# A change to a kernel

A Trainium2 kernel in Tile. Each change is traced through the code before it is run; then its result is given, and at the end why.

## The inputs

From the reference program:

~~~python
D_MODEL = 1024
BATCH = 1
SEQ = 256
DEPTH = 2
F32 = jnp.float32
CHUNK = 64
MIX_HALF = D_MODEL // 2
A_HEADS = 4
A_DK = MIX_HALF // A_HEADS
A_DV = MIX_HALF // A_HEADS
B_HEADS = 4
B_DK = MIX_HALF // (2 * B_HEADS)
B_DV = MIX_HALF // B_HEADS
GLA_LOWRANK = 16
GLA_GATE_NORMALIZER = 16.0
C_HEADS = 4
C_DK = MIX_HALF // (2 * C_HEADS)
C_DV = MIX_HALF // C_HEADS
ROPE_THETA = 10000.0
D_HEADS = 4
D_DK = MIX_HALF // D_HEADS
D_DV = MIX_HALF // D_HEADS
CONV_WIDTH = 3
N_EXPERTS = 16
N_GROUPS = 4
EXPERTS_PER_GROUP = N_EXPERTS // N_GROUPS
TOP_K = 2
D_EXPERT = D_MODEL
DISPATCH_BLOCK = 128
ALPHA = (2.0 * DEPTH) ** 0.25
BETA = (8.0 * DEPTH) ** -0.25
N_AB = (DEPTH + 1) // 2
N_CD = DEPTH // 2
LN_EPS = 1e-5
NORM_EPS = 1e-6
AB_SPLITS = (A_HEADS * A_DK, A_HEADS * A_DK, A_HEADS * A_DK, A_HEADS * A_DV, A_HEADS * A_DV,
             B_HEADS * B_DK, B_HEADS * B_DK, B_HEADS * B_DV, B_HEADS * B_DV, GLA_LOWRANK, GLA_LOWRANK)
AB_VALUE_COLS = (3, 7)
~~~

The reference program's inputs, by name, type and shape:

~~~text
x: float32 [1, 256, 1024]
ab_w_in: float32 [1, 1024, 4128]
ab_b_in: float32 [1, 4128]
hgrn_lb: float32 [3, 512]
gla_gk_up: float32 [1, 2, 16, 256]
gla_gk_b: float32 [1, 2, 256]
hgrn_norm: float32 [1, 512]
gla_norm: float32 [1, 512]
ab_w_out: float32 [1, 1024, 1024]
cd_w_in: float32 [1, 1024, 3600]
cd_b_in: float32 [1, 3600]
mlstm_conv_w: float32 [1, 3, 1024]
mlstm_conv_b: float32 [1, 1024]
mlstm_fgate_b: float32 [1, 2, 4]
ret_norm: float32 [1, 512]
mlstm_norm: float32 [1, 512]
cd_w_out: float32 [1, 1024, 1024]
ln_mix_g: float32 [2, 1024]
ln_mix_b: float32 [2, 1024]
ln_ffn_g: float32 [2, 1024]
ln_ffn_b: float32 [2, 1024]
router_w: float32 [1024, 16]
router_b: float32 [16]
moe_w1: float32 [2, 16, 1024, 1024]
moe_w3: float32 [2, 16, 1024, 1024]
moe_w2: float32 [2, 16, 1024, 1024]
~~~

## The kernel

This version passes the check below. Parts that the changes do not touch are left out, as marked.

~~~python
import math
from contextlib import ExitStack, nullcontext
import numpy as np
import concourse.bass as bass
import concourse.tile as tile
from concourse import mybir
from concourse._compat import with_exitstack
F32 = mybir.dt.float32
F32R = mybir.dt.float32r
BF = mybir.dt.bfloat16
I32 = mybir.dt.int32
AF = mybir.ActivationFunctionType
OP = mybir.AluOpType
AX = mybir.AxisListType.X
ENG = mybir.EngineType
D = 1024
T = 256
NE = 16
ALPHA = 4.0 ** 0.25
LN_EPS = 1e-5
NORM_EPS = 1e-6
NEG = -1e30
RING = 23
WORK = 8
SMALL = 25
WIDE = 8
FIRST = (4, 5)
PLACE = (0, 1, 15, 14, 2, 13, 3, 12, 4, 11, 5, 6, 7, 8, 9, 10)
def _tables():
    a = np.arange(128)
    row, col = a[:, None], a[None, :]
    same = (row // 64) == (col // 64)
# ... lines 33 to 72 left out
    for g, parts in groups.items():
        at = 0
        for n, v in parts.items():
            cols[n] = (g, at, v.shape[1])
            at += v.shape[1]
        arrays[g] = np.concatenate([np.asarray(v, f) for v in parts.values()], 1)
    i = np.arange(256)[None, None, :]
# ... lines 80 to 88 left out
_TAB, _COLS = _tables()
_EXTRA = {f"tab_{n}": v for n, v in _TAB.items()}
def _bcast(ap, n, off=0):
    return bass.AP(tensor=ap.tensor, offset=ap.offset + off, ap=[[0, 128], [1, n]])
@with_exitstack
def tile_trunk(ctx, tc, x, ab_w_in, ab_b_in, hgrn_lb, gla_gk_up, gla_gk_b, hgrn_norm, gla_norm, ab_w_out,
               cd_w_in, cd_b_in, conv_w, conv_b, fgate_b, ret_norm, mlstm_norm, cd_w_out,
               ln_mix_g, ln_mix_b, ln_ffn_g, ln_ffn_b, router_w, router_b, w1, w3, w2, tab_kept, tab_ab, tab_cd, dec, out, stage=99):
    nc = tc.nc
    V, S, G, PE = nc.vector, nc.scalar, nc.gpsimd, nc.tensor
    fx = ctx.enter_context(tc.tile_pool(name="fx", bufs=1))
    rg = ctx.enter_context(tc.tile_pool(name="rg", bufs=RING))
    wk = ctx.enter_context(tc.tile_pool(name="wk", bufs=WORK))
    sm = ctx.enter_context(tc.tile_pool(name="sm", bufs=SMALL))
    wd = ctx.enter_context(tc.tile_pool(name="wd", bufs=WIDE))
    pp = ctx.enter_context(tc.tile_pool(name="pp", bufs=8, space=bass.MemoryType.PSUM))
    cnt = [0]
    def nm(s):
        cnt[0] += 1
        return f"{s}_{cnt[0]}"
    live = []
    def ring(shape, dt=F32, name="r"):
        t = rg.tile([128] + shape, dt, tag="r", name=nm(name))
        live.append(t)
        assert len(live) <= RING, [x_.name for x_ in live]
        return t
    def free(*ts):
        for t in ts:
            n = [i for i, x_ in enumerate(live) if x_ is t]
            assert n, t.name
            live.pop(n[0])
    def work(shape, dt=F32, name="w"):
        return wk.tile(shape, dt, tag="w", name=nm(name))
    def small(shape, dt=F32, name="s"):
        return sm.tile(shape, dt, tag="s", name=nm(name))
    def wide(shape, dt=F32, name="s"):
        return wd.tile(shape, dt, tag="wd", name=nm(name))
    def bank(shape=(128, 512), name="ps"):
        return pp.tile(list(shape), F32, tag="ps", name=nm(name))
    def mm(o, l, r, start, stop):
        return PE.matmul(o, l, r, start=start, stop=stop, skip_group_check=True)
    def load_rows(src, r0, name="w"):
        t = ring([2, 1024], name=name)
        src = src[:, r0:r0 + 256].rearrange("o (k p) f -> p (o k) f", p=128) if len(src.shape) == 3 else \
            src[r0:r0 + 256].rearrange("(k p) f -> p k f", p=128)
        nc.sync.dma_start(t, src)
        return t
    tabs = {"kept": fx.tile([128, _TAB["kept"].shape[1]], F32, name="kept")}
    def c(n):
        g, o, w = _COLS[n]
        return tabs[g][:, o:o + w]
    def ones():
        return c("ones").to_broadcast([128, 128])
    def load_tab(g, src, dt):
        t = ring([_TAB[g].shape[1]], dt, name="tab")
        (nc.sync if dt == F32 else nc.gpsimd).dma_start(t, src)
        tabs[g] = t
    h = ring([2, 1024], name="h")
    nc.sync.dma_start(tabs["kept"], tab_kept)
    for t in range(2):
        nc.sync.dma_start(h[:, t, :], x[0, t * 128:(t + 1) * 128, :])
    ident = c("ident")
    swap = ident.rearrange("p (b c s) -> p c b s", b=2, c=2)
    eps = fx.tile([128, 2], F32, name="eps")
    G.memset(eps[:, 0:1], LN_EPS)
    G.memset(eps[:, 1:2], NORM_EPS)
    bsel = fx.tile([128, 8], F32R, name="bsel")
    V.tensor_copy(bsel, c("bsel"))
    brows = {}
    def bias_rows(src, n):
        brow = brows[0] = work([128, 512], F32R, name="brow")
        G.tensor_scalar(brow.rearrange("p (a b) -> p a b", a=4), ident[:, None, :].to_broadcast([128, 4, 128]), 0.0,
                        None, op0=OP.mult)
        b = work([8, 512], name="b8")
        nc.sync.dma_start(b[:n], src)
        def split_(after=None):
            with tc.issue_after(after.ins) if after else nullcontext():
                V.tensor_copy(brow[0:n], b[:n])
            V.tensor_tensor(brow[32:32 + n], b[:n], brow[0:n].bitcast(F32), op=OP.subtract)
            V.tensor_copy(brow[64:64 + n], brow[0:n])
            V.tensor_copy(brow[96:96 + n], brow[32:32 + n])
        return split_
    lnc = fx.tile([128, 64], F32, name="lnc")
    rows = work([128, 3, 128], name="rows")
    def load_bank_rows(i, srcs, q):
        at = 0
        for ap, k in srcs:
            q.dma_start(rows[at:at + k, i, :], ap)
            at += k
    def bank_cols(i, n):
        ps = bank()
        PE.transpose(ps[:, :n], rows[:n, i, :], ident[:n, :n])
        return ps[:, :n]
    def ln_load():
        load_bank_rows(1, [(a.rearrange("l (r q) -> (l r) q", q=128), 16)
                           for a in (ln_mix_g, ln_mix_b, ln_ffn_g, ln_ffn_b)], G)
    def ln_params():
        V.tensor_copy(lnc, bank_cols(1, 64))
    def ln_cols(ffn, l):
        g, b = 32 * ffn + 8 * l, 32 * ffn + 16 + 8 * l
        return lnc[:, g:g + 8], lnc[:, b:b + 8]
    def split(hi, lo, src, eng=None):
        S.activation(hi, src, AF.Copy)
        return (eng or V).tensor_tensor(lo, src, hi.bitcast(F32), op=OP.subtract)
    def transposed(src, hi, lo, t, blocks):
        ts = slice(t * 128, (t + 1) * 128)
        for b, cols in blocks:
            ps = bank()
            for k in range(4):
                PE.transpose(ps[:, k * 128:(k + 1) * 128], cols[:, k * 128:(k + 1) * 128], ident)
            last = split(hi[:, 4 * b:4 * b + 4, ts], lo[:, 4 * b:4 * b + 4, ts],
                         ps.rearrange("p (k t) -> p k t", k=4))
        return last
    def halves(t):
        return [(b, h[:, t, b * 512:(b + 1) * 512]) for b in range(2)]
    class Proj:
        def __init__(self, src, jobs, xh, xl, ahead, engines):
            self.src, self.jobs, self.xh, self.xl = src, jobs, xh, xl
            self.raw, self.pieces, self.ahead, self.engines = {}, {}, ahead, engines
            self.most, self.reserve = 4, 0
            self.loaded = self.conv = self.held = 0
            self.parts, self.order = [], []
            for j, job in enumerate(jobs):
                small_ = job[1] <= 64
                self.parts += [(j, 0, 8)] if small_ else [(j, 0, 4), (j, 4, 4)]
                self.order += [(j, 0, 8)] if small_ else [(j, k, 2) for k in range(0, 8, 2)]
        def load(self, most, reserve=0):
            while self.loaded < len(self.parts) and self.held < most and len(live) < RING - reserve:
                j, k0, n = self.parts[self.loaded]
                c0, w = self.jobs[j][:2]
                t = ring([n, w], name="wc")
                nc.sync.dma_start(t, self.src[k0 * 128:(k0 + n) * 128, c0:c0 + w].rearrange("(k p) f -> p k f", p=128))
                for k in range(n):
                    self.raw[j, k0 + k] = (t, k, k == n - 1)
                self.loaded += 1
                self.held += 1
        def convert(self, upto):
            while self.conv < min(upto, len(self.order)):
                j, k0, n = self.order[self.conv]
                if (j, k0) not in self.raw:
                    return
                w = self.jobs[j][1]
                pc = ring([2, n, w], F32R, name="pc")
                t, k, last = [self.raw.pop((j, k0 + i)) for i in range(n)][-1]
                src = t[:, k + 1 - n:k + 1, :]
                split(pc[:, 0], pc[:, 1], src, *self.engines(self.conv))
                self.pieces[j, k0] = pc
                self.conv += 1
# ... lines 237 to 240 left out
        def run(self):
            ps = None
            for i, (j, k0, n) in enumerate(self.order):
                c0, w, mode, done = self.jobs[j]
                if k0 == 0:
# ... lines 246 to 275 left out
    def drain(g):
        for _ in g:
            pass
    class Mix:
        def __init__(self):
            self.side, self.rate, self.acc = [], 0.0, 0.0
        def add(self, gen):
            self.side.append(gen)
        def soon(self, gen):
            self.side.insert(0, gen)
        def step(self):
            while self.side:
                try:
                    next(self.side[0])
                    return True
                except StopIteration:
                    self.side.pop(0)
            return False
        def run(self, main):
            for _ in main:
                self.acc += self.rate
                while self.acc >= 1.0:
                    self.acc -= 1.0
                    if not self.step():
                        self.acc = 0.0
        def finish(self):
            while self.step():
                pass
    def rsqrt(dst, src, scale, ecol, w):
        y = small([128, 16], name="rs_y")[:, :w]
        S.activation(y, src, AF.Ln, scale=scale, bias=eps[:, ecol:ecol + 1])
        S.activation(y, y, AF.Exp, scale=-0.5)
        v = small([128, 16], name="rs_v")[:, :w]
        V.tensor_scalar(v, src, scale, eps[:, ecol:ecol + 1], op0=OP.mult, op1=OP.add)
        u = small([128, 16], name="rs_u")[:, :w]
        V.tensor_tensor(u, y, y, op=OP.mult)
        V.tensor_tensor(u, u, v, op=OP.mult)
        V.tensor_scalar(u, u, -0.5, 1.5, op0=OP.mult, op1=OP.add)
        return V.tensor_tensor(dst, u, y, op=OP.mult)
    def moments(ys):
        st = small([128, 12], name="bst")
        for q in range(2):
            V.bn_stats(st[:, q * 6:q * 6 + 6], ys[q])
        mv = small([128, 2], name="bmv")
        V.bn_aggr(mv, st)
        return mv
    def normalise(ys, t):
        mv = moments(ys)
        rs, nm_ = small([128, 1], name="lrs"), small([128, 1], name="lnm")
        rsqrt(rs, mv[:, 1:2], 1.0, 0, 1)
        V.scalar_tensor_tensor(nm_, mv[:, 0:1], -1.0, rs, op0=OP.mult, op1=OP.mult)
        S.activation(h[:, t, 512:1024], ys[1], AF.Identity, bias=nm_, scale=rs)
        V.tensor_scalar(h[:, t, 0:512], ys[0], rs, nm_, op0=OP.mult, op1=OP.add)
# ... lines 329 to 337 left out
        def gained(t):
            for hf in range(2):
                with tc.issue_after(last.ins):
                    V.scalar_tensor_tensor(hs[t][hf], zs[t][hf], mv[:, t, 0:1], gb[hf][0], op0=OP.subtract, op1=OP.mult)
# ... lines 342 to 353 left out
    def ln_rows(ffn, l, tiles=None):
        gb = tiles or [[work([128, 512], name="lnb") for _ in range(2)] for _ in range(2)]
        for hf in range(2):
            for o, a in zip(gb[hf], ((ln_mix_g, ln_mix_b), (ln_ffn_g, ln_ffn_b))[ffn]):
                nc.sync.dma_start(o, _bcast(a, 512, l * 1024 + hf * 512))
        return gb
    def gain_bias(eng, t, gb, to=None):
        to = h if to is None else to
        for hf in range(2):
            cs = slice(hf * 512, hf * 512 + 512)
            eng.tensor_tensor(to[:, t, cs], h[:, t, cs], gb[hf][0], op=OP.mult)
            eng.tensor_tensor(to[:, t, cs], to[:, t, cs], gb[hf][1], op=OP.add)
    def preload_after(ins, tables="natural_log_exp_and_others"):
        with tc.issue_after(ins.ins):
            S.preload_act_table_set(tables)
    def head_scale(os_):
        ss = small([128, 2, 4], name="ss")
        for t in range(2):
            sq = work([128, 512], name="sq")
            S.activation(sq, os_[t], AF.Square)
            V.tensor_reduce(ss[:, t, :], sq.rearrange("p (h d) -> p h d", h=4), axis=AX, op=OP.add)
        r = small([128, 8], name="hr")
        rsqrt(r, ss.rearrange("p t h -> p (t h)"), 1.0 / 128, 1, 8)
        return r
    def head_apply(os_, r, gate):
        for t in range(2):
            for i in range(4):
                sl = slice(i * 128, (i + 1) * 128)
                V.scalar_tensor_tensor(gate(t)[:, sl], os_[t][:, sl], r[:, 4 * t + i:4 * t + i + 1], gate(t)[:, sl],
                                       op0=OP.mult, op1=OP.mult)
    def head_norm(os_, gate):
        head_apply(os_, head_scale(os_), gate)
    class OutProj:
        def __init__(self, w_t, ks):
            self.w, self.ks, self.pcs, self.ys = w_t, ks, {}, None
        def conv(self, i):
            k = self.ks[i]
            pc = ring([2, 1024], F32R, name="po")
            split(pc[:, 0], pc[:, 1], self.w[k // 2][:, k % 2, :], G if k % 2 else V)
            if k % 2:
                free(self.w[k // 2])
            self.pcs[i] = pc
        def mms(self, i, t, halves_=(0, 1)):
            k = self.ks[i]
            ts = slice(t * 128, t * 128 + 128)
            a, b = self.mh[:, k, ts], self.ml[:, k, ts]
            for hf in halves_:
                o, cs = self.ys[t][hf], slice(hf * 512, hf * 512 + 512)
                mm(o, a, self.pcs[i][:, 0, cs], i == 0, False)
                mm(o, a, self.pcs[i][:, 1, cs], False, False)
                mm(o, b, self.pcs[i][:, 0, cs], False, i == 7)
        def first(self):
            self.ys = [[bank(), bank()] for _ in range(2)]
            for i in range(4):
                for t in range(2):
                    self.mms(i, t)
                    yield
                free(self.pcs.pop(i))
                self.conv(i + 4)
        def second(self, t, hf):
            for i in range(4, 8):
                self.mms(i, t, (hf,))
    def mixer_ab(front, fill):
# ... lines 417 to 423 left out
        bcols = fx.tile([128, 8], F32, name="bcols")
# ... lines 425 to 432 left out
        def ev_f(d):
            def f(ps):
                for t in range(2):
                    z = work([128, 512], name="fz")
                    S.activation(z, ps[t], AF.Sigmoid)
                    V.tensor_tensor(z, z, olb, op=OP.mult)
                    V.tensor_tensor(fA[:, d, t, :], z, lbv, op=OP.add)
                    G.tensor_scalar(kA[:, d, t, :], fA[:, d, t, :], -1.0, 1.0, op0=OP.mult, op1=OP.add)
            return f
        def ev_qa(ps):
            for m in range(4):
                S.activation(qT[:, m, :], ps[m // 2][:, (m % 2) * 256:(m % 2) * 256 + 256], AF.Silu,
                             bias=bcols[:, m:m + 1])
        def ev_r(ps):
            S.activation(rT[0:32], ps[0][:32, :256], AF.Identity, bias=rbias)
            mix.soon(decays_b())
# ... lines 449 to 463 left out
        def ev_v(sl):
            def f(ps):
                for t in range(2):
                    S.activation(vAB[:, t, sl], ps[t], AF.Copy)
            return f
        def gate(ps, sl):
            for t in range(2):
                st["sig"] = S.activation(mixed[:, t, sl], ps[t], AF.Silu)
                G.tensor_tensor(mixed[:, t, sl], mixed[:, t, sl], gains[:, sl], op=OP.mult)
        def ev_ga(ps):
            gate(ps, slice(0, 512))
            pj.ahead, pj.most = 2, 2
            mix.add(scan_a())
            mix.add(setup_next())
            mix.rate = 1.3
        def ev_gb(ps):
            gate(ps, slice(512, 1024))
            preload_after(st["sig"])
            free(misc)
        def ev_qkb(ps):
            for m in range(2):
                V.tensor_scalar(qT[:, 4 + m, :], ps[0][:, m * 256:m * 256 + 256], bcols[:, 4 + m:5 + m], 0.125,
                                op0=OP.add, op1=OP.mult)
            for m in range(2):
                S.activation(kB[:, 1, m, :], ps[1][:, m * 256:m * 256 + 256], AF.Identity, bias=bcols[:, 6 + m:7 + m])
            mix.soon(turn_kb())
        def turn_kb():
            for _ in range(1):
                yield
            for t in range(2):
                pt = bank()
                for m in range(2):
                    PE.transpose(pt[:, m * 128:m * 128 + 128], kB[:, 1, m, t * 128:t * 128 + 128], ident)
                S.activation(kB[:, 0, t, :], pt[:, :256], AF.Copy)
        def ev_vb(ps):
            ev_v(slice(512, 1024))(ps)
            mix.add(scan_b())
# ... lines 501 to 511 left out
        def am(d):
            return c("af") if d == 0 else c("ab")
        def um(d):
            return c("uf") if d == 0 else c("ub")
        def mask(d, r):
            return c("mf" if d == 0 else "mb").bitcast(I32)[r, None, None, r].to_broadcast([64, 2, 2, 64])
        HALF = (slice(0, 64), slice(64, 128))
        CH = ((0, 1, 2), (3, 2, 1))
        def after(d, n):
            t, q = divmod(CH[d][n] + 1 - 2 * d, 2)
            return t, HALF[q]
        def scan_a():
# ... lines 524 to 538 left out
            U = {}
            def s0(d):
                for t in range(2):
                    ps = bank()
                    for n in range(2):
                        mm(ps, um(d), lfA[n][:, d, t, :], n == 0, n == 1)
                    e = work([128, 512], name="e4")
                    S.activation(e, ps, AF.Exp)
                    V.tensor_tensor(kst[:, d, t, :], kA[:, d, t, :], e, op=OP.mult)
# ... lines 548 to 637 left out
        def scan_b():
# ... lines 639 to 643 left out
            U = {}
            def s0(d):
                ps = bank((128, 2, 256))
                for t in range(2):
                    for n in range(2):
                        mm(ps[:, t], um(d), lfB[:, n, t, d * 256:d * 256 + 256], n == 0 and t == 0, n == 1)
                e = work([128, 2, 256], name="e4")
                S.activation(e, ps, AF.Exp, scale=1.0 / 16)
                V.tensor_tensor(kst[d], kB[:, 0], e, op=OP.mult)
# ... lines 653 to 763 left out
        def setup_next():
            moe_setup()
            ln_params()
            yield
            yield from fold_router()
            fc.setup()
            yield
        def engines(i):
            return (G if i % 4 == 3 else V,)
# ... lines 773 to 800 left out
    class Follow:
        def __init__(self, src, pj, fill, order):
            self.src, self.pj, self.fill, self.w = src, pj, fill, []
            self.order = order
            self.op = OutProj(self.w, [order[0] + i for i in range(4)] + [order[1] + i for i in range(4)])
        def load(self, reserve):
            if self.pj.loaded < len(self.pj.parts):
                return
            while len(self.w) < 4 and len(live) < RING - reserve:
                self.w.append(load_rows(self.src, len(self.w) * 256))
            if len(self.w) == 4:
                self.fill(reserve)
        def convert(self):
            for i in range(4):
                self.op.conv(i)
                yield
# ... lines 817 to 823 left out
        cs = [slice(128 * k, 128 * k + 512) for k in order]
# ... lines 825 to 846 left out
    CD_JOBS = [(2560, 512, "tok"), (3584, 16, "feat"), (1536, 512, "feat"), (2048, 512, "feat"), (0, 512, "tok"),
               (512, 512, "tok"), (3072, 512, "tok"), (1024, 512, "tok")]
    class FrontCD:
        def __init__(self):
            self.on = False
            self.cols, self.gcol = fx.tile([128, 40], F32, name="cdcols"), fx.tile([16, 1], F32, name="cdg")
            self.fgb = fx.tile([128, 2, 4], F32, name="fgb")
        def load(self):
            G.dma_start(self.gcol, cd_b_in[0, 3584:3600].rearrange("(p o) -> p o", o=1))
            G.dma_start(self.fgb, _bcast(fgate_b, 8).rearrange("p (d h) -> p d h", d=2))
            load_bank_rows(2, [(cd_b_in[0, 1536:2560].rearrange("(r q) -> r q", q=128), 8),
                               (conv_w[0].rearrange("w (r q) -> (w r) q", q=128), 24),
                               (conv_b[0].rearrange("(r q) -> r q", q=128), 8)], G)
        def setup(self):
            V.tensor_copy(self.cols, bank_cols(2, 40))
        def rows(self):
            bias_rows(cd_b_in[0, 0:3584].rearrange("(r q) -> r q", q=512), 7)()
        def params(self):
            self.on = True
            self.tab = t = ring([2048], name="cdt")
            n = _TAB["cd"].shape[1]
            nc.sync.dma_start(t[:, :n], tab_cd)
            tabs["cd"] = t
            self.gains = t[:, n:n + 1024]
            for i, a in enumerate((ret_norm, mlstm_norm)):
                nc.sync.dma_start(self.gains[:, i * 512:i * 512 + 512], _bcast(a, 512))
        def rest(self):
            pass
        def alloc(self):
            self.xh, self.xl = ring([8, 256], F32R, name="xh"), ring([8, 256], F32R, name="xl")
# ... lines 877 to 892 left out
    def mixer_cd(pj, fc, front, fill):
# ... lines 894 to 903 left out
        def ev_gates(ps):
            z = work([16, 256], name="gz")
            preload_after(S.activation(z, ps[0][:16, :256], AF.Identity, bias=fc.gcol))
            pt = bank()
            for t in range(2):
                PE.transpose(pt[:, t * 16:t * 16 + 16], z[:, t * 128:t * 128 + 128], ident[:16, :16])
            V.tensor_copy(gt_, pt[:, :32].rearrange("p (t e) -> p t e", t=2))
            mix.add(scan_gates())
            mix.rate = 1.0
# ... lines 913 to 931 left out
        def gate(ps, sl, fn):
            for t in range(2):
                st["sig"] = S.activation(mixed[:, t, sl], ps[t], fn)
                G.tensor_tensor(mixed[:, t, sl], mixed[:, t, sl], gains[:, sl], op=OP.mult)
        def ev_gc(ps):
            gate(ps, slice(0, 512), AF.Silu)
            preload_after(st["sig"])
        def ev_od(ps):
            gate(ps, slice(512, 1024), AF.Sigmoid)
            preload_after(st["sig"])
            st["od"] = True
            join_d()
        def ev_vd(ps):
            vd = ring([2, 4, 132], name="vd")
            st["vd"] = vd
            G.memset(vd[:, :, :, 128:129], 1.0)
            for t in range(2):
                S.activation(vd[:, t, :, 0:128], ps[t].rearrange("p (h d) -> p h d", h=4), AF.Copy)
# ... lines 950 to 964 left out
        def ev_vc(ps):
            vc = ring([2, 512], name="vc")
            st["vc"] = vc
            for t in range(2):
                S.activation(vc[:, t, :], ps[t], AF.Copy)
            mix.add(scan_c1())
            gb = ln_rows(1, 0)
            for t_ in range(2):
                gain_bias(G, t_, gb)
        def scan_gates():
# ... lines 975 to 991 left out
            F_ = fp[:, :16].rearrange("p (t d h) -> p t d h", t=2, d=2)
# ... lines 993 to 1009 left out
            M = []
# ... lines 1011 to 1028 left out
        def scan_d():
# ... lines 1030 to 1032 left out
            U = {}
            for _ in range(4):
                yield
            def s1(hd):
# ... lines 1037 to 1040 left out
                W = []
                for d in range(2):
# ... lines 1043 to 1049 left out
                    E_ = work([128, 3, 128], name="E_")
# ... lines 1051 to 1063 left out
            def s2(hd):
                W = U.pop(hd)
# ... lines 1066 to 1095 left out
        def join_d():
            if "hd" in st and "od" in st:
                hD, r = st["hd"]
                head_apply([hD[:, t, :] for t in range(2)], r, lambda t: mixed[:, t, 512:1024])
                free(hD)
        def scan_c1():
# ... lines 1102 to 1105 left out
            dect = ring([2, 4, 256], name="dect")
            nc.sync.dma_start(dect, dec.rearrange("p (t h i) -> p t h i", t=2, h=4))
            for t in range(2):
                ps = bank()
                for m in range(4):
                    PE.transpose(ps[:, m * 128:m * 128 + 128], qkc[:, t, m * 128:m * 128 + 128], ident)
                ts = slice(t * 128, t * 128 + 128)
                S.copy(qz[:, :, ts], ps[:, 0:256].rearrange("p (m i) -> p m i", m=2))
# ... lines 1114 to 1120 left out
            U = {}
            def s1(hd):
                sp = bank((128, 2, 256))
                for tj in range(2):
                    mm(sp[:, tj, :], kz[:, hd, tj * 128:tj * 128 + 128], qz[:, hd // 2, :], True, True)
                w = work([128, 2, 256], name="rw_")
                V.tensor_tensor(w, sp, dect[:, :, hd, :], op=OP.mult)
                U[hd] = w
            def s2(hd):
                hs = slice(hd * 128, hd * 128 + 128)
                for ti in range(2):
                    for tj in range(2):
                        mm(oc[ti][:, hs], U[hd][:, tj, ti * 128:ti * 128 + 128], st["vc"][:, tj, hs],
                           hd == 0 and tj == 0, tj == 1)
            for i in range(5):
                if i < 4:
# ... lines 1137 to 1150 left out
    rw = fx.tile([128, 2, 8, 16], F32, name="rw")
    raw = {}
    rsum = fx.tile([128, 2, 16], F32, name="rsum")
    rc = fx.tile([128, 2, 16], F32, name="rc")
    rb = fx.tile([128, 16], F32, name="rb")
    tri = fx.tile([128, 128], BF, name="tri")
    zg = fx.tile([128, 2, 192], F32, name="zg")
    po = fx.tile([128, 2, 32], F32, name="po")
    flat = fx.tile([128, 2], BF, name="flat")
    qg = fx.tile([128, 2, 2, NE], F32, name="qg")
    turn = fx.tile([1, 2, NE], I32, name="turn")
    most = turn[:, 1, 0:1]
    def moe_load():
        raw[0] = work([128, 8, 16], name="rw0")
        G.dma_start(raw[0], router_w.rearrange("(k p) e -> p k e", p=128))
        G.dma_start(rb, _bcast(router_b, 16))
    def moe_setup():
        G.tensor_copy(tri, c("lt").bitcast(F32))
        G.memset(flat[:, 0:1], 0.0)
        G.memset(flat[:, 1:2], 1.0)
    def fold_router():
        ps = bank()
        for l in range(2):
            V.tensor_tensor(rw[:, l], raw[0], ln_cols(0, l)[0][:, :, None].to_broadcast([128, 8, 16]), op=OP.mult)
        part = work([128, 2, 16], name="rws")
        V.tensor_reduce(part, rw.rearrange("p l k e -> p l e k"), axis=AX, op=OP.add)
        for k in range(8):
            mm(ps[:16, 0:2], raw[0][:, k, :], lnc[:, 16 + k:32:8], k == 0, k == 7)
        col = small([16, 2], name="rcc")
        V.tensor_copy(col, ps[:16, 0:2])
        yield
        ps = bank()
        mm(ps[:, 32:64], ones(), part.rearrange("p l e -> p (l e)"), True, True)
        V.tensor_copy(rsum, ps[:, 32:64].rearrange("p (l e) -> p l e", l=2))
        for l in range(2):
            mm(ps[:, 16 * l:16 * l + 16], col[:, l:l + 1].to_broadcast([16, 128]), ident[:16, :16], False, True)
        V.tensor_copy(rc, ps[:, :32].rearrange("p (l e) -> p l e", l=2))
    EC = (ENG.PE, ENG.Activation, ENG.DVE)
    EP = EC + (ENG.Pool,)
    LARGE = [PLACE.index(r) for r in range(7)]
    class FrontMoE:
        def __init__(self, l, ex):
            self.l, self.ex = l, ex
        def alloc(self):
            self.hT = ring([8, 256], name="hT")
            self.acc = ring([2, 1024], name="acc")
            self.lg = None
        def half(self, t, hf):
            return h[:, t, hf * 512:hf * 512 + 512]
        def part(self, t, hf):
            if not (t or hf):
                self.st = [small([128, 12], name="bst") for _ in range(2)]
                self.mv = small([128, 2, 2], name="bmv")
            V.bn_stats(self.st[t][:, hf * 6:hf * 6 + 6], self.half(t, hf))
            if hf:
                V.bn_aggr(self.mv[:, t, :], self.st[t])
        def turn(self, t, q):
            ts = slice(t * 128, (t + 1) * 128)
            if self.lg is None:
                self.lg = bank()
            ps, z = bank(), self.half(t, q)
            for k in range(4):
                PE.transpose(ps[:, k * 128:(k + 1) * 128], z[:, k * 128:(k + 1) * 128], ident)
            S.copy(self.hT[:, 4 * q:4 * q + 4, ts], ps.rearrange("p (k t) -> p k t", k=4))
            for k in range(4):
                kk = 4 * q + k
                self.last = mm(self.lg[:, t * 16:t * 16 + 16], self.hT[:, kk, ts], rw[:, self.l, kk, :],
                               t == kk == 0, kk == 7)
        def end(self):
            self.turn(0, 1)
            self.rs, self.nm = small([128, 2], name="lrs"), small([128, 2], name="lnm")
            rsqrt(self.rs, self.mv[:, :, 1], 1.0, 0, 2)
            V.scalar_tensor_tensor(self.nm, self.mv[:, :, 0], -1.0, self.rs, op0=OP.mult, op1=OP.mult)
            self.lgs = wide([128, 2, 16], name="lgs")
            for t in range(2):
# ... lines 1226 to 1232 left out
        def norm(self, after):
            self.rows = gb = [[work([128, 512], name="lnb") for _ in range(2)] for _ in range(2)]
            for i in range(4):
                ps = bank()
                with tc.issue_after(self.last.ins):
                    mm(ps, ident[:, i:i + 1].to_broadcast([128, 128]), self.gb, True, True)
                with tc.issue_after(after.ins):
                    S.activation(gb[i % 2][i // 2], ps, AF.Copy, scale=ALPHA)
            G.tensor_scalar(h[:, 0], h[:, 0], self.rs[:, 0:1], self.nm[:, 0:1], op0=OP.mult, op1=OP.add)
            with tc.issue_after(after.ins):
                S.activation(h[:, 1], h[:, 1], AF.Identity, bias=self.nm[:, 1:2], scale=self.rs[:, 1:2])
        def lift(self, after):
            for t in range(2):
                with tc.issue_after(after.ins):
                    gain_bias(V, t, self.rows, self.acc)
        def gains(self):
            self.gb = work([128, 512], name="gb")
            G.memset(self.gb, 0.0)
            for i, a in enumerate((ln_mix_g, ln_mix_b)):
                nc.sync.dma_start(self.gb[2 * i:2 * i + 2], a[self.l].rearrange("(r q) -> r q", q=512))
    def route(fr):
        def sm_(shape, name, dt=F32):
            return (wide if shape == [16] else small)([128, 2] + shape, dt, name=name)
        lg = fr.lgs
        m, r = sm_([1], "r_m"), sm_([1], "r_r")
        V.tensor_reduce(m, lg, axis=AX, op=OP.max, negate=True)
# ... lines 1259 to 1274 left out
        before = c("before").rearrange("p (i j) -> p i j", i=4)[:, None].to_broadcast([128, 10, 4, 4])
# ... lines 1276 to 1278 left out
        V.tensor_tensor(gt, xj, xi, op=OP.is_gt)
        V.tensor_tensor(eq, xj, xi, op=OP.is_equal)
        V.tensor_tensor(eq, eq, before, op=OP.mult)
        V.tensor_tensor(eq, eq, gt, op=OP.add)
        V.tensor_reduce(rk, eq, axis=AX, op=OP.add)
# ... lines 1284 to 1306 left out
        V.tensor_tensor(g, sc, r.to_broadcast([128, 2, 16]), op=OP.mult)
        V.tensor_tensor(g, g, oh, op=OP.mult)
        V.tensor_reduce(m, g, axis=AX, op=OP.add)
        V.reciprocal(m, m)
        V.tensor_tensor(g, g, m.to_broadcast([128, 2, 16]), op=OP.mult)
# ... lines 1312 to 1318 left out
        V.tensor_reduce(rank, g3, axis=AX, op=OP.add)
# ... lines 1320 to 1333 left out
    def moe(l, fr, nxt):
# ... lines 1335 to 1342 left out
        def of(i):
            return [(q, g)[z][:, :, first:first + 1] if not i else qg[:, z, :, i:i + 1] for z in range(2)]
        def gather(grp, at=0, last=4, after=None):
            n = last - at
            if grp not in xgs:
                xgs[grp] = ring([8, 256], name="xg")
            xg = xgs[grp][:, :, at * 64:last * 64]
            pg = work([128, 2, n, 64], name="pg")
            for t in range(2):
                V.tensor_tensor(pg[:, t], c("iota")[:, None, :].to_broadcast([128, n, 64]),
                                (qg[:, 0, t, grp * 4 + at:grp * 4 + last] if grp + at else of(0)[0][:, t])[:, :, None]
                                .to_broadcast([128, n, 64]),
                                op=OP.is_equal)
            for b, w in ((0, 2), (2, 2), (4, 4)) if n == 1 else ((0, 2), (2, 2), (4, 2), (6, 2)):
                ps = bank()[:, :w * n * 64].rearrange("p (k s) -> p k s", k=w)
                for kk in range(w):
                    for t in range(2):
                        with tc.issue_after(after.ins) if after else nullcontext():
                            mm(ps[:, kk, :], h[:, t, (b + kk) * 128:(b + kk + 1) * 128],
                               pg[:, t].rearrange("p e s -> p (e s)"), kk == 0 and t == 0, t == 1)
                if w > 2:
                    o = xg[:, b:b + w]
                    V.tensor_tensor(o, ps, lng[:, b:b + w, None].to_broadcast([128, w, 64]), op=OP.mult)
                    moved[0] = V.tensor_tensor(o, o, lnb[:, b:b + w, None].to_broadcast([128, w, 64]), op=OP.add)
                for kk in range(w if w == 2 else 0):
                    k = b + kk
                    if kk:
                        S.activation(xg[:, k, :], ps[:, kk, :], AF.Identity, bias=lnb[:, k:k + 1], scale=lng[:, k:k + 1])
                    else:
                        moved[0] = V.tensor_scalar(xg[:, k, :], ps[:, kk, :], lng[:, k:k + 1], lnb[:, k:k + 1],
                                                   op0=OP.mult, op1=OP.add)
                after = (yield) or after
        def add(t, oc, ps):
            hs = acc[:, t, oc * 512:oc * 512 + 512]
            V.tensor_tensor(hs, hs, ps, op=OP.add)
        def slots(e, b):
            qv = small([128, 2], name="qb")
            V.tensor_scalar(qv, of(e)[0][:, :, 0], -64.0 - 32 * b, None, op0=OP.add)
            return qv
        def picked(e, b, to=po):
            qv = slots(e, b)
            for t in range(2):
                V.tensor_scalar(to[:, t, :], c("iota")[:, 0:32], qv[:, t:t + 1], None, op0=OP.is_equal)
        def rare_in(ps, xo, po=po):
            ps = ps[:, 0:256].rearrange("p (k s) -> p k s", k=8)
            for k in range(8):
                for t in range(2):
                    mm(ps[:, k, :], h[:, t, k * 128:(k + 1) * 128], po[:, t, :], k == 0 and t == 0, t == 1)
            V.tensor_tensor(xo, ps, lng[:, :, None].to_broadcast([128, 8, 32]), op=OP.mult)
            V.tensor_tensor(xo, xo, lnb[:, :, None].to_broadcast([128, 8, 32]), op=OP.add)
        def rare_up(ps, xo, a, si, piece):
            for k in range(8):
                for p in range(2):
                    for cc in range(2):
                        o = 64 * p + 32 * cc
                        mm(ps[o:o + 32, :], xo[:, k, :], piece(p, k, cc), k == 0, k == 7)
            S.activation(si[64:128], ps[0:64], AF.Silu)
            V.tensor_tensor(a[0:64], ps[64:128], si[64:128], op=OP.mult)
        def rare_down(e, b, banks, a, tiles, into, piece):
            y, si, ov = tiles
            ba, bb = banks
            ht = ov[:, 256:512].rearrange("p (j s) -> p j s", j=4)
            zo = si[:, 0:320].rearrange("p (t s) -> p t s", t=2)
            for j in range(4):
                PE.transpose(bb[:, j * 64:j * 64 + 64], a[0:64, j * 128:j * 128 + 128], ident[0:64, 0:64])
            S.copy(ht, bb[:, 0:256].rearrange("p (j s) -> p j s", j=4))
            V.memset(zo, 0.0)
            qv = slots(e, b)
            for t in range(2):
                V.tensor_scalar(zo[:, t].rearrange("p (b s) -> p b s", b=5)[:, 0::2, :],
                                c("iota")[:, None, 0:32].to_broadcast([128, 3, 32]),
                                qv[:, t:t + 1], of(e)[1][:, t], op0=OP.is_equal, op1=OP.mult)
            for oc in range(2):
                for t in range(2):
                    PE.transpose(ba[:, (oc * 2 + t) * 128:(oc * 2 + t + 1) * 128], zo[:, t, 32 * oc:32 * oc + 128], ident)
            V.tensor_copy(si, ba)
            for j in range(4):
                for gp in range(4):
                    kk, oc = gp // 2 * 4 + j, gp % 2
                    mm(bb[32 * gp:32 * gp + 32, :], ht[:, j, gp // 2 * 32:gp // 2 * 32 + 32], piece(2, kk, oc),
                       j == 0, j == 3)
            S.copy(y, bb)
            for t in range(2):
                for oc in range(2):
                    g_ = si[:, (2 * oc + t) * 128:(2 * oc + t + 1) * 128]
                    if into is not None:
                        mm(into[t][oc], g_, y, False, False)
                        continue
                    ps = (ba, bb)[oc]
                    mm(ps, g_, y, True, True)
                    add(t, oc, ps)
        def large(banks, tiles):
            ov, bufs = tiles[2], (tiles[3], tiles[0], tiles[1])
            xo = ov[:, 0:256].rearrange("p (k s) -> p k s", k=8)
            of_ = ov[:, 256:320].rearrange("p (t s) -> p t s", t=2)
            def block(e, n, at, b):
                def piece(p, k, cc):
                    to = bufs[cc] if p < 2 else bufs[0]
                    src = (w1, w3, w2)[p][l, at, k * 128:k * 128 + 128, cc * 512:cc * 512 + 512]
                    G.dma_start(to, src.rearrange("o p f -> p (o f)"))
                    return to
                with tc.If(n > 64 + 32 * b):
                    picked(e, b, of_)
                    rare_in(banks[0], xo, of_)
                    rare_up(banks[1], xo, tiles[0], tiles[1], piece)
                    rare_down(e, b, banks, tiles[0], tiles[:3], None, piece)
                    if b < 5:
                        block(e, n, at, b + 1)
            with tc.If(nc.values_load(most[0:1, 0:1], engines=EP, min_val=0, max_val=256) > 95):
                for e in LARGE:
                    n = nc.values_load(turn[0:1, 0, e:e + 1], engines=EP, min_val=0, max_val=256)
                    if e < len(FIRST):
                        at = slice(FIRST[e], FIRST[e] + 1)
                    else:
                        at = bass.ds(nc.values_load(turn[0:1, 1, e:e + 1], engines=(ENG.Pool,), min_val=0,
                                                    max_val=NE - 1), 1)
                    block(e, n, at, 1)
        drain(gather(0, 0, 1))
        ex.fill(0)
        yb = ys = zs = pair = None
        for i in range(NE):
# ... lines 1464 to 1467 left out
            v = nc.values_load(n_, engines=EC, min_val=0, max_val=256)
            vp = nc.values_load(n_, engines=(ENG.PE,), min_val=0, max_val=256)
            si, act, ht, ov = (work([128, 512], name=n_) for n_ in ("si", "act", "ht", "ov"))
            if not i:
                fr.lift(moved[0])
            if i == 8:
                large([bank(), bank()], [act, si, ov, ht])
            picked(i, 0)
            def piece(p, k, cc):
                return (w1s, w3s, w2s)[p][k // 2][:, k % 2, cc * 512:cc * 512 + 512]
            def up(ps, gate, sl, b, start):
                for k in (2 * b, 2 * b + 1):
                    for o, ws in ((gate, w1s), (64 - gate, w3s)):
                        for cc in range(2):
                            m = mm(ps[o + 32 * cc:o + 32 * cc + 32, :], xg[:, k, sl],
                                   ws[b][:, k % 2, cc * 512:cc * 512 + 512], start and k == 0, k == 7)
                return m
            ha, hb, hc = bank(), bank(), [bank(), bank()]
# ... lines 1486 to 1501 left out
            S.activation(si[0:64], hb[64:128], AF.Silu)
            V.tensor_tensor(act[0:64], ha[64:128], si[64:128], op=OP.mult)
            V.tensor_tensor(act[64:128], hb[0:64], si[0:64], op=OP.mult)
            cols = [slice(0, 256), slice(256, 512)]
            for t in range(2):
# ... lines 1507 to 1511 left out
            if not i:
                drain(gather(0, 1, 4, last))
            if i % 4 == 3 and i < NE - 1:
                free(xgs[i // 4])
                drain(gather(i // 4 + 1))
# ... lines 1517 to 1523 left out
            if odd:
                pt = bank()
                for oc in range(2):
                    for t in range(2):
                        PE.transpose(pt[:, (oc * 2 + t) * 128:(oc * 2 + t + 1) * 128],
                                     zg[:, t, 64 * oc:64 * oc + 128], ident)
                gt = work([128, 512], name="gt")
                last = S.copy(gt, pt)
            if i == NE - 1:
                zs = [[bank(), bank()] for _ in range(2)]
                for t in range(2):
                    for oc in range(2):
                        mm(zs[t][oc], ident, acc[:, t, oc * 512:oc * 512 + 512], True, False)
            for cs in cols:
                pt = bank()
                for j in range(2):
                    PE.transpose(pt[:, j * 128:j * 128 + 128], act[:, cs][:, j * 128:j * 128 + 128], swap)
                S.copy(ht[:, cs], pt[:, 0:256])
            hv = ht.rearrange("p (j c s) -> p j c s", j=4, c=2)
            w2s = ex.get(i, 2)
            pb = [bank(), bank()]
            with tc.If(v > 64):
                rare_down(i, 0, pb, ov, [act, si, ov], zs, piece)
            if not odd:
                yb = [bank(), bank()]
                ys = [work([128, 512], name="y") for _ in range(2)]
            for kk in range(8):
                cc, j = divmod(kk, 4)
                for oc in range(2):
                    r = slice(64 * (oc ^ odd), 64 * (oc ^ odd) + 64)
                    last = mm(yb[oc][r, :], hv[:, j, cc, :], w2s[kk // 2][:, kk % 2, oc * 512:oc * 512 + 512], kk == 0, kk == 7)
                if kk % 2:
                    free(w2s[kk // 2])
# ... lines 1557 to 1560 left out
            if i == NE - 1:
                free(xgs[i // 4])
            if i == 8 and nxt is not None:
                nxt.rows()
            if i == NE - 1 and nxt is None:
                lr = ring([4, 512], name="lnb")
                gb = ln_rows(1, l, [[lr[:, 0], lr[:, 1]], [lr[:, 2], lr[:, 3]]])
# ... lines 1568 to 1589 left out
    class Experts:
        def __init__(self, l, after=None):
            self.l, self.n, self.tiles, self.after, self.known = l, 0, {}, after, False
        def fill(self, reserve):
            while len(live) < RING - reserve and self.n < 12 * NE:
                t, i = divmod(self.n, 12)
                if t >= len(FIRST):
                    if not self.known:
                        return
                    if not i:
                        r_ = nc.values_load(turn[0:1, 1, t:t + 1], engines=(ENG.SP,), min_val=0, max_val=NE - 1)
                        self.at = bass.ds(r_, 1)
                else:
                    self.at = slice(FIRST[t], FIRST[t] + 1)
                p, r = (i % 2, i // 2) if i < 8 else (2, i - 8)
                self.tiles.setdefault((t, p), []).append(load_rows((w1, w3, w2)[p][self.l, self.at], r * 256))
# ... lines 1606 to 1608 left out
        def get(self, t, p):
            ts = self.tiles.pop((t, p))
            assert len(ts) == 4
            return ts
    def engines(i):
        return (G if i % 4 == 3 or i < 2 else V,)
    pj = Proj(cd_w_in[0], CD_JOBS, None, None, 3, engines)
    fc = None if stage == 2 else FrontCD()
    def early(reserve):
        pj.load(2, reserve + 1)
        if pj.loaded == 2 and not fc.on:
            fc.params()
        pj.load(7, reserve + 1)
# ... lines 1622 to 1667 left out
_INS = ["x", "ab_w_in", "ab_b_in", "hgrn_lb", "gla_gk_up", "gla_gk_b", "hgrn_norm", "gla_norm", "ab_w_out",
        "cd_w_in", "cd_b_in", "mlstm_conv_w", "mlstm_conv_b", "mlstm_fgate_b", "ret_norm", "mlstm_norm", "cd_w_out",
        "ln_mix_g", "ln_mix_b", "ln_ffn_g", "ln_ffn_b", "router_w", "router_b", "moe_w1", "moe_w3", "moe_w2"]
def kernel(**inputs):
# ... lines 1672 to 1676 left out
    for name, a in given:
        arrays[f"in_{name}_dram"] = a
        args.append(nc.dram_tensor(f"in_{name}_dram", a.shape, mybir.dt.from_np(a.dtype), kind="ExternalInput").ap())
    args.append(nc.dram_tensor("out_0_dram", (1, T, D), F32, kind="ExternalOutput").ap())
# ... lines 1681 to 1685 left out
~~~

## The check

Each version is built for the chip and then run in the instruction-level simulator with its race detector on. The run must end, and the outputs must be finite and agree with the reference within bounds. A version can fail by a data race, a semaphore race, a deadlock, NaN or inf, wrong values, a read of memory that it has not written, or a refusal by the build. The simulator fills memory that was never written with NaN and refuses most reads of bytes that still belong to an earlier tile. Tile gives a tile its slot at its first write; tiles of one tag take their slots in the order in which the code first writes them, while other ready work may be reordered; a deadlock over slots is found when the kernel is built. The race detector takes semaphore waits and drains, with what follows from them, as order. Queue order serves between TensorE's matmuls and transposes, except in the row-tile case below; on another engine it does not order a compute instruction's write after an earlier compute instruction's read, whatever the distance. It also counts as data races, when nothing orders them, two engines on one PSUM bank and 32-partition quadrant, reads included; two matmuls from different row tiles of one tiling mode into one bank and quadrant; and two Pool instructions in which different Q7 cores both read or both write the same 16 partitions, the cores being counted from each operand's start partition. A wait on an engine's compute instruction covers its earlier compute instructions. Most reads of SBUF or PSUM bytes last written under another tensor's name are refused, padding included.

## Change 1, to the kernel above

~~~diff
--- before.py
+++ after.py
@@ -127,10 +127,16 @@
         return pp.tile(list(shape), F32, tag="ps", name=nm(name))
     def mm(o, l, r, start, stop):
         return PE.matmul(o, l, r, start=start, stop=stop, skip_group_check=True)
+    def paired(z, k):
+        o = 256 * (k // 2) + k % 2
+        return z[:, o:o + 255:2]
     def load_rows(src, r0, name="w"):
         t = ring([2, 1024], name=name)
-        src = src[:, r0:r0 + 256].rearrange("o (k p) f -> p (o k) f", p=128) if len(src.shape) == 3 else \
+        src = src[:, r0:r0 + 256].rearrange("o (p k) f -> p (o k f)", k=2) if len(src.shape) == 3 else \
             src[r0:r0 + 256].rearrange("(k p) f -> p k f", p=128)
+        if len(src.shape) == 2:
+            nc.sync.dma_start(t.rearrange("p k f -> p (k f)"), src)
+            return t
         nc.sync.dma_start(t, src)
         return t
     tabs = {"kept": fx.tile([128, _TAB["kept"].shape[1]], F32, name="kept")}
@@ -180,10 +186,19 @@
         PE.transpose(ps[:, :n], rows[:n, i, :], ident[:n, :n])
         return ps[:, :n]
     def ln_load():
-        load_bank_rows(1, [(a.rearrange("l (r q) -> (l r) q", q=128), 16)
-                           for a in (ln_mix_g, ln_mix_b, ln_ffn_g, ln_ffn_b)], G)
+        for i, a in enumerate((ln_mix_g, ln_mix_b)):
+            G.dma_start(rows[64 + 8 * i:72 + 8 * i, 1:3, :].rearrange("r a q -> r (a q)"),
+                        a.rearrange("l (b q) -> (l b) q", q=256))
+        for i, a in enumerate((ln_ffn_g, ln_ffn_b)):
+            G.dma_start(rows[16 * i:16 * i + 16, 1, :], a.rearrange("l (r q) -> (l r) q", q=128))
     def ln_params():
-        V.tensor_copy(lnc, bank_cols(1, 64))
+        V.tensor_copy(lnc[:, 32:64], bank_cols(1, 32))
+        ps = bank()
+        two = rows[64:80, 1:3, :].rearrange("r a q -> r (a q)")
+        for k in range(2):
+            PE.transpose(ps[:, 16 * k:16 * k + 16], paired(two, k), ident[64:80, 64:80])
+        V.tensor_copy(lnc[:, 0:32].rearrange("p (a k) -> p k a", k=2),
+                      ps[:, 0:32].rearrange("p (k a) -> p k a", k=2))
     def ln_cols(ffn, l):
         g, b = 32 * ffn + 8 * l, 32 * ffn + 16 + 8 * l
         return lnc[:, g:g + 8], lnc[:, b:b + 8]
@@ -1162,7 +1177,7 @@
     most = turn[:, 1, 0:1]
     def moe_load():
         raw[0] = work([128, 8, 16], name="rw0")
-        G.dma_start(raw[0], router_w.rearrange("(k p) e -> p k e", p=128))
+        G.dma_start(raw[0].rearrange("p (b k) e -> p b k e", k=2), router_w.rearrange("(b p k) e -> p b k e", p=128, k=2))
         G.dma_start(rb, _bcast(router_b, 16))
     def moe_setup():
         G.tensor_copy(tri, c("lt").bitcast(F32))
@@ -1210,7 +1225,7 @@
                 self.lg = bank()
             ps, z = bank(), self.half(t, q)
             for k in range(4):
-                PE.transpose(ps[:, k * 128:(k + 1) * 128], z[:, k * 128:(k + 1) * 128], ident)
+                PE.transpose(ps[:, k * 128:(k + 1) * 128], paired(z, k), ident)
             S.copy(self.hT[:, 4 * q:4 * q + 4, ts], ps.rearrange("p (k t) -> p k t", k=4))
             for k in range(4):
                 kk = 4 * q + k
@@ -1358,7 +1373,7 @@
                 for kk in range(w):
                     for t in range(2):
                         with tc.issue_after(after.ins) if after else nullcontext():
-                            mm(ps[:, kk, :], h[:, t, (b + kk) * 128:(b + kk + 1) * 128],
+                            mm(ps[:, kk, :], paired(h[:, t], b + kk),
                                pg[:, t].rearrange("p e s -> p (e s)"), kk == 0 and t == 0, t == 1)
                 if w > 2:
                     o = xg[:, b:b + w]
@@ -1387,7 +1402,7 @@
             ps = ps[:, 0:256].rearrange("p (k s) -> p k s", k=8)
             for k in range(8):
                 for t in range(2):
-                    mm(ps[:, k, :], h[:, t, k * 128:(k + 1) * 128], po[:, t, :], k == 0 and t == 0, t == 1)
+                    mm(ps[:, k, :], paired(h[:, t], k), po[:, t, :], k == 0 and t == 0, t == 1)
             V.tensor_tensor(xo, ps, lng[:, :, None].to_broadcast([128, 8, 32]), op=OP.mult)
             V.tensor_tensor(xo, xo, lnb[:, :, None].to_broadcast([128, 8, 32]), op=OP.add)
         def rare_up(ps, xo, a, si, piece):
@@ -1404,7 +1419,7 @@
             ht = ov[:, 256:512].rearrange("p (j s) -> p j s", j=4)
             zo = si[:, 0:320].rearrange("p (t s) -> p t s", t=2)
             for j in range(4):
-                PE.transpose(bb[:, j * 64:j * 64 + 64], a[0:64, j * 128:j * 128 + 128], ident[0:64, 0:64])
+                PE.transpose(bb[:, j * 64:j * 64 + 64], paired(a[0:64], j), ident[0:64, 0:64])
             S.copy(ht, bb[:, 0:256].rearrange("p (j s) -> p j s", j=4))
             V.memset(zo, 0.0)
             qv = slots(e, b)
@@ -1438,7 +1453,7 @@
             def block(e, n, at, b):
                 def piece(p, k, cc):
                     to = bufs[cc] if p < 2 else bufs[0]
-                    src = (w1, w3, w2)[p][l, at, k * 128:k * 128 + 128, cc * 512:cc * 512 + 512]
+                    src = (w1, w3, w2)[p][l, at, 256 * (k // 2) + k % 2:256 * (k // 2) + 256:2, cc * 512:cc * 512 + 512]
                     G.dma_start(to, src.rearrange("o p f -> p (o f)"))
                     return to
                 with tc.If(n > 64 + 32 * b):
@@ -1537,7 +1552,7 @@
             for cs in cols:
                 pt = bank()
                 for j in range(2):
-                    PE.transpose(pt[:, j * 128:j * 128 + 128], act[:, cs][:, j * 128:j * 128 + 128], swap)
+                    PE.transpose(pt[:, j * 128:j * 128 + 128], paired(act[:, cs], j), swap)
                 S.copy(ht[:, cs], pt[:, 0:256])
             hv = ht.rearrange("p (j c s) -> p j c s", j=4, c=2)
             w2s = ex.get(i, 2)
~~~

### Trace

1. Hunks in order.
   - New `paired(z, k)` gives a column view with step 2.
   - `load_rows` changes the 3-D source layout, and its DMA goes through a flattened ring tile.
   - `ln_load` puts mix gains and biases at `rows[64:80, 1:3]` and ffn ones at `rows[0:32, 1]`.
   - `ln_params` uses two PSUM banks (tag "ps") and writes `lnc` in two parts.
   - `moe_load` changes the row order of `raw[0]`.
   - `FrontMoE.turn`, `gather` and `rare_in` read `h` through `paired`.
   - `rare_down` and the `act` transposes read through `paired`.
   - `large.piece` reads DRAM rows with step 2.

2. `paired`: `o = 256 * (k // 2) + k % 2`, slice `o:o+255:2`. At k=0 the columns are 0, 2, ..., 254, which is 128 of them. At k=3, o=257 and the columns are 257..511. At k=7, o=769, end 1024, last column 1023. Does a count over an uneven end round up? The existing `lnc[:, 16 + k:32:8]` at k=7 is 23:32:8 and must give 2 columns for `ps[:16, 0:2]`, so it does. No view leaves its tensor. The meaning is feature(k, p) = 256(k//2) + 2p + k%2.

3. `load_rows`, expert case. `(w1, w3, w2)[p][self.l, self.at]` has shape [1, 1024, 1024], and 256 rows are cut. `"o (p k) f -> p (o k f)"` with k=2 gives [128, 2048]. Strides of k and f are 1024 and 1 with f=1024, so they merge; o has count 1, as in the `p (o f)` merge of `piece`. Partition p holds rows r0+2p and r0+2p+1. The source is now 2-D, so the new branch writes `t.rearrange("p k f -> p (k f)")`, also [128, 2048]. Sub-tile k%2 of tile k//2 holds row 256(k//2)+2p+k%2, equal to step 2.
   The 2-D case becomes 3-D after its rearrange and skips the branch, so its old layout stays. `OutProj` needs that old order. The construction of `Follow` is left out, but its class treats `self.src` as a plain matrix; nothing printed passes it a 3-D source.

4. `ln_load`. For i=0, `rows[64:72, 1:3]` flattened is [8, 256], and `"l (b q) -> (l b) q"` is [8, 256]. For i=1 the partitions are 72..79. Does this hit the rows that `FrontCD.load` puts in index 2? Those are 8+24+8 = 40 rows, partitions 0..39; the new bytes lie at 64..79. The ffn rows take 0..31 of index 1. All regions are disjoint, and each is written before `ln_params` reads it, with Tile tracking the tile.

5. `ln_params`, ffn part: `bank_cols(1, 32)` returns column 16i+8l+r, put at 32 onward. Formerly the ffn rows were 32..63, giving the same columns, so `ln_cols(1, l)` is unchanged.
   Mix part: `two` is [16, 256]. Transpose k reads columns 2p+k of row a = 8i+4l+b into `ps[:, 16k + a]`. The copy sends (k, a) to column 2a+k = 16i+8l+2b+k. For i=1, l=1, b=3, k=1 that is 31, feature 768+2p+1, which matches k=7 of step 2. Shapes are [128, 2, 16] on both sides.

6. Operand legality of that transpose. Input and identity both start at partition 64 with 16 partitions; `ident[64:80, 64:80]` is a 16 by 16 identity. The Trainium skill's tensor engine page allows start partitions 0/32/64/96 for a row position, and the output starts at 0. Could there be a bank clash across row tiles? Both transposes into this `ps` come from partition 64; the row-0 transpose from `bank_cols` goes to another bank. A reused slot is first read out by an engine whose read the next writer waits on. The two transposes write disjoint columns and accumulate nothing, so clearing has-written bits in between changes no data.

7. PSUM slots. The first bank's only reader, the copy to `lnc[:, 32:64]`, precedes the second bank's first write. The number live at one point therefore does not rise above what the one bank took. No wait on a later instruction is added; no cycle follows. PE's transposes proceed in code order here.

8. `moe_load`. Destination [128, 4, 2, 16], source `"(b p k) e -> p b k e"`, row 256b+2p+k; index 2b+k is K. Only dim 0 steps partitions on the SBUF side. In `fold_router`, `raw[0]` times `ln_cols(0,l)[0]` now matches feature by feature, as does `mm(raw[0][:, k, :], lnc[:, 16+k:32:8])`, whose columns are the biases of l=0 and 1 for K=k. `rsum` and `rc` are sums over all features and do not depend on the order.

9. `turn`. For q=1, k=2, z starts at feature 512, and `paired` gives 512+256+2p. It lands in hT index 6, where feature(6, p) = 768+2p. `rw[:, l, 6]` agrees. For q=0, k=0 it is 2p. Every product of the logit pairs equal features; only the summation order differs in fp32.

10. `gather` and `rare_in`. `paired(h[:, t], b+kk)` is [128, 128], with output partition p = feature(b+kk, p). The gains at `lng[:, b+kk]` should be the mix columns; the assignment in `moe` is left out, while every printed permuted use agrees with them. `up` pairs `xg[:, k, sl]` with `ws[b][:, k % 2]`, b=k//2: same rows by step 3. `norm` and `lift` use token-major `h` and plain gain rows, untouched.

11. The hidden side. `act[:, cs]` has 256 columns. For cs=0, j=0 gives even columns and j=1 odd columns; for the second half, 256+2p+j. They land in ht block J = 2*half+j. In the down product kk=4cc+j; `w2s[kk//2][:, kk%2]` holds row 512cc+256(j//2)+2p+j%2. At kk=7: tile 3, row 768+2p+1, and ht block 3 of cc=1 is hidden 512+257+2p. Equal. `swap` only permutes the partition blocks of `act`, from (b c s) to (c b s).

12. `rare_down`: `paired(a[0:64], j)` at j=3 reads 257..511, matching `piece(2, kk, oc)` with kk=4+3. `large.piece` at k=7 takes rows 769:1024:2, 128 rows; at k=0, 0:256:2, 128 rows. [1, 128, 512] folds to [128, 512], the size of `to`. The last dim stays contiguous, and DRAM rows may stride.

13. Does a step of 8 bytes in PE reads break a rule? The skill's SBUF page counts later dims as element steps and only asks for element alignment, which fp32 views starting at odd columns meet. Cachelines concern speed.

14. Forecast. No fault is established. The riskiest access is the transpose pair from partition 64 and its columns in `lnc`; the closing line is `lnc[:, 0:32].rearrange("p (a k) -> p k a", k=2)`, giving 16i+8l+2b+k. Residual risk lies in the left-out uses of the mix columns and in routing near-ties under a changed fp32 order. The version is expected to pass.

Verdict before the run: it passes the check (chance of passing: 87 in 100).

### Result

The version passed the check. It also gave the right result on a Trainium2 chip.

## Why change 1 passed

A near version failed with a data race:

~~~text
PsumBankConflict: PSUM bank conflict (core 0): PE WRITE(ps_162_1179) and the earlier PE WRITE(ps_162_1179) both use PSUM bank 7, partitions 0-31, and nothing orders them: the earlier instruction is PE instruction #630 and engine PE is only synchronized with PE instructions through #598. PSUM collision: two Tensor Engine matmuls from different row tiles (stationary operands at SBUF partitions 0 and 32, tiling mode 32x128) write the same PSUM bank quadrant (partitions 0-127 and 0-127) without ordering. The PE array runs different row tiles of one tiling mode concurrently; on trn2 this is NRT error 1004 (PSUM_COLLISION) at 4 or more fp32 columns per matmul and silently wrong sums at 1-2 columns [cut]
~~~

From that version to this one:

~~~diff
--- before.py
+++ after.py
@@ -188,17 +188,16 @@
     def ln_load():
         for i, a in enumerate((ln_mix_g, ln_mix_b)):
-            G.dma_start(rows[8 * i:8 * i + 8, 1:3, :].rearrange("r a q -> r (a q)"),
+            G.dma_start(rows[64 + 8 * i:72 + 8 * i, 1:3, :].rearrange("r a q -> r (a q)"),
                         a.rearrange("l (b q) -> (l b) q", q=256))
         for i, a in enumerate((ln_ffn_g, ln_ffn_b)):
-            G.dma_start(rows[32 + 16 * i:48 + 16 * i, 1, :], a.rearrange("l (r q) -> (l r) q", q=128))
+            G.dma_start(rows[16 * i:16 * i + 16, 1, :], a.rearrange("l (r q) -> (l r) q", q=128))
     def ln_params():
+        V.tensor_copy(lnc[:, 32:64], bank_cols(1, 32))
         ps = bank()
-        two = rows[0:16, 1:3, :].rearrange("r a q -> r (a q)")
+        two = rows[64:80, 1:3, :].rearrange("r a q -> r (a q)")
         for k in range(2):
-            PE.transpose(ps[:, 16 * k:16 * k + 16], paired(two, k), ident[:16, :16])
-        PE.transpose(ps[:, 32:64], rows[32:64, 1, :], ident[32:64, 32:64])
+            PE.transpose(ps[:, 16 * k:16 * k + 16], paired(two, k), ident[64:80, 64:80])
         V.tensor_copy(lnc[:, 0:32].rearrange("p (a k) -> p k a", k=2),
                       ps[:, 0:32].rearrange("p (k a) -> p k a", k=2))
-        V.tensor_copy(lnc[:, 32:64], ps[:, 32:64])
     def ln_cols(ffn, l):
         g, b = 32 * ffn + 8 * l, 32 * ffn + 16 + 8 * l
~~~

The riskiest place is `ln_params`, where the LayerNorm parameters are transposed by several small TensorE instructions. Here the ffn rows start at partition 0 and go through `bank_cols(1, 32)`, which takes its own `bank()`. The two mix transposes both read `two = rows[64:80, 1:3, :]` into a second `ps`. They start at partition 64, so each PSUM tile is written from one row tile only. Tile never gives two live tiles one bank.

The near version shows what this prevents. It wrote one `ps` from `rows[0:16, 1:3, :]` (partition 0, 16 rows) and then from `rows[32:64, 1, :]` (partition 32, 32 rows). The message names stationary operands at SBUF partitions 0 and 32, tiling mode 32x128, both writing ps_162_1179 in bank 7. Disjoint columns, 0 to 31 and 32 to 63, did not help, since the conflict is per bank and quadrant. The rule is in the message and in the Trainium skill's PSUM page: different row tiles of one mode need ordering, and TensorE queue order does not give it. The kernel before the change used one 64-row transpose from partition 0, so it had no pair.

The values hold because `rearrange("p (a k) -> p k a", k=2)` puts parameter columns in the order that `paired` gives features and that the expert rows follow.

The trace in hindsight. The forecast was right. Step 6 decided it: it asked about row tiles, found both mix transposes at partition 64, and put the partition-0 transpose in another bank. Steps 5, 8, 9 and 11 rightly matched the feature order. Step 7 is false in "precedes the second bank's first write": that is code order only. The copy is on VectorE and the second transposes on TensorE, and nothing printed makes TensorE wait for it, so both banks can be live at once; the tag has 8 slots. The clean build settles the slot doubt, and the clean run settles the near-ties of step 14 for this input. Step 10 rested on the left-out assignment of `lng`; the right values make the mix columns likely there.

To carry over. When one transpose is split into several with small row counts, list the start partition of each stationary operand and its PSUM bank, and keep different row tiles of one tiling mode in separate PSUM tiles, even where their columns are disjoint.
